# A change to a kernel

A Trainium2 kernel in raw Bass. Each change is traced through the code before it is run; then its result is given, and at the end why.

## The inputs

From the reference program:

~~~python
D_MODEL = 1024
BATCH = 1
SEQ = 512
DEPTH = 2
N_MEM = 256
N_HEADS = 4
HEAD_DIM = 64
BRANCH_W = N_HEADS * HEAD_DIM
N_BRANCH = 5
ROPE_THETA = 500000.0
ROT_64 = 16
ROT_32 = 8
Q_BLOCK = 128
IDX_HEADS = 8
IDX_DIM = 32
TOPK_MAX = 256
MOBA_BLOCK = 256
MOBA_TOPK = 3
MOBA_Q_CHUNK = 64
DIFF_DIM = 32
Q_LORA = 256
KV_LORA = 128
MLA_NOPE = 64
MLA_ROPE = 32
MLA_V = 64
DN_ALPHA = (2 * DEPTH) ** 0.25
DN_BETA = (8 * DEPTH) ** -0.25
LN_EPS = 1e-5
RMS_EPS = 1e-6
IN_LAYOUT = (
    ("a_q", BRANCH_W), ("a_k", BRANCH_W), ("a_v", BRANCH_W),
    ("i_q", IDX_HEADS * IDX_DIM), ("i_k", IDX_DIM), ("i_w", IDX_HEADS),
    ("b_q", BRANCH_W), ("b_k", BRANCH_W), ("b_v", BRANCH_W),
    ("c_q", BRANCH_W), ("c_k", BRANCH_W), ("c_v", BRANCH_W),
    ("d_cq", Q_LORA), ("d_ckv", KV_LORA), ("d_kr", MLA_ROPE),
    ("e_q", BRANCH_W),
    ("z", N_BRANCH * BRANCH_W),
    ("g", N_BRANCH * D_MODEL),
)
IN_WIDTH = sum(s for _, s in IN_LAYOUT)
def setup_inputs(seed: int = 0) -> dict:
    key = jax.random.key(seed)
    ks = jax.random.split(key, 16)
    f32 = jnp.float32
    def nrm(k, shape, scale):
        return jax.random.normal(k, shape, f32) * scale
    return {
        "x": nrm(ks[0], (BATCH, SEQ, D_MODEL), 1.0),
        "mem": nrm(ks[1], (BATCH, N_MEM, D_MODEL), 1.0),
        "ln0_g": 1.0 + nrm(ks[2], (D_MODEL,), 0.02),
        "ln0_b": nrm(ks[3], (D_MODEL,), 0.02),
        "w_in": nrm(ks[4], (DEPTH, D_MODEL, IN_WIDTH), D_MODEL ** -0.5),
        "mla_q_norm": 1.0 + nrm(ks[5], (DEPTH, Q_LORA), 0.02),
        "w_uq": nrm(ks[6], (DEPTH, Q_LORA, N_HEADS * (MLA_NOPE + MLA_ROPE)), Q_LORA ** -0.5),
        "mla_kv_norm": 1.0 + nrm(ks[7], (DEPTH, KV_LORA), 0.02),
        "w_ukv": nrm(ks[8], (DEPTH, KV_LORA, N_HEADS * (MLA_NOPE + MLA_V)), KV_LORA ** -0.5),
        "diff_lam": nrm(ks[9], (DEPTH, 4, DIFF_DIM), 0.1),
        "diff_norm": 1.0 + nrm(ks[10], (DEPTH, 2 * DIFF_DIM), 0.02),
        "w_mem_kv": nrm(ks[11], (DEPTH, D_MODEL, 2 * BRANCH_W), D_MODEL ** -0.5),
        "w_branch": nrm(ks[12], (DEPTH, N_BRANCH, BRANCH_W, D_MODEL), BRANCH_W ** -0.5 * DN_BETA),
        "w_out": nrm(ks[13], (DEPTH, D_MODEL, D_MODEL), D_MODEL ** -0.5 * DN_BETA),
        "ln_g": 1.0 + nrm(ks[14], (DEPTH, D_MODEL), 0.02),
        "ln_b": nrm(ks[15], (DEPTH, D_MODEL), 0.02),
    }
def setup_inputs(seed=0):
    import zlib
    import numpy as np
    out = dict(_drawn_inputs(seed))
    spreads = {}
    factors = {'mem': 7.104,
     'ln0_g': 2.775,
     'ln0_b': 2.668,
     'mla_q_norm': 8.0,
     'w_uq': 5.112,
     'mla_kv_norm': 8.0,
     'w_ukv': 3.924,
     'diff_lam': 8.0,
     'diff_norm': 8.0,
     'w_mem_kv': 6.735}
    for name, (base, spread) in spreads.items():
        noise = np.random.default_rng([zlib.crc32(name.encode()), seed]).standard_normal(out[name].shape)
        drawn = base * np.exp(spread * noise) if base else spread * noise
        out[name] = __import__('jax').numpy.asarray(drawn.astype(out[name].dtype))
    for name, factor in factors.items():
        out[name] = (out[name] * factor).astype(out[name].dtype)
    return out
~~~

## The kernel

This version passes the check below. Parts that the changes do not touch are left out, as marked.

~~~python
from contextlib import ExitStack
import numpy as np
import concourse.bass as bass
from concourse import mybir
F32 = mybir.dt.float32
F32R = mybir.dt.float32r
ALU = mybir.AluOpType
ACT = mybir.ActivationFunctionType
AX = mybir.AxisListType
P = 128
D = 1024
T = 512
DEPTH = 2
NT = T // P
KD = D // P
MEM = 256
NH = 4
HD = 64
BW = NH * HD
N_BRANCH = 5
IH, ID = 8, 32
TOPK = min(256, T // 4)
ROUNDS = TOPK // 8
QL, KVL = 256, 128
MR = 32
ROPE_THETA = 500000.0
ALPHA = (2 * DEPTH) ** 0.25
LN_EPS = 1e-5
RMS_EPS = 1e-6
MASKED = -1.0e30
TAKEN = -3.0e38
NAMES = [("a_q", BW), ("a_k", BW), ("a_v", BW), ("i_q", IH * ID), ("i_k", ID), ("i_w", IH),
         ("b_q", BW), ("b_k", BW), ("b_v", BW), ("c_q", BW), ("c_k", BW), ("c_v", BW),
         ("d_cq", QL), ("d_ckv", KVL), ("d_kr", MR), ("e_q", BW), ("z", N_BRANCH * BW), ("g", N_BRANCH * D)]
OFF = {}
# ... lines 36 to 39 left out
IN_WIDTH = _at
BRANCH = {b: i for i, b in enumerate("ABCDE")}
SCALE = {"A": HD ** -0.5, "B": HD ** -0.5, "C": (HD // 2) ** -0.5, "D": (HD + MR) ** -0.5, "E": HD ** -0.5}
UNITS = {"A": 16, "B": 16, "C": 32, "D": 16, "E": 16}
CHUNKS = {
# ... lines 45 to 54 left out
WIDTH = {c: sum(w for _, w in r) for c, r in CHUNKS.items()}
WIDTH["O0"] = WIDTH["O1"] = 512
ORDER = ["E", "IX", "A1", "A0", "gE0", "gE1", "B1", "B0", "gA0", "gA1", "C1", "C0", "D0", "D1",
         "gB0", "gB1", "gC0", "gC1", "gD0", "gD1", "O0", "O1"]
def att_steps(b):
    n = UNITS[b]
    out = []
    for i in range(n + 2):
        step = []
        if i >= 2:
            step.append(("V", b, i - 2))
        if 1 <= i <= n:
            step.append(("T", b, i - 1))
        if i < n:
            step.append(("S", b, i))
        out.append(step)
    return out
def plan():
    groups = [(c, kh, t) for c in ORDER for kh in range(2) for t in range(NT)]
    at = {g: i for i, g in enumerate(groups)}
    extra = [[] for _ in groups]
    def spread(steps, first, last):
        a, b = at[first], at[last]
        for i, s in enumerate(steps):
            extra[a + (i * (b - a + 1)) // len(steps)].extend(s)
    halves = [(c, kh) for c in ORDER for kh in range(2)]
    for i in range(1, len(halves)):
        c, kh = halves[i - 1]
        extra[at[(c, kh, 0)]].append(("split",) + halves[i])
        if c[0] == "g" and kh == 0:
            extra[at[(c, 0, 1)]].append(("splitb", c))
    start = [("mkv",), ("split", "E", 0), ("xj", 0, 0), ("xj", 0, 1), ("xj", 1, 0), ("xj", 1, 1)]
    extra[at[("E", 0, 0)]] += [("xj", 2, 0), ("xj", 2, 1)]
    extra[at[("E", 0, 1)]] += [("xj", 3, 0), ("xj", 3, 1)]
    spread([[("ej", t)] for t in range(NT)], ("E", 1, 1), ("IX", 0, 0))
    spread(att_steps("E"), ("IX", 0, 1), ("A0", 0, 3))
    spread([[("ixj", t)] for t in range(NT)], ("IX", 1, 1), ("A1", 0, 0))
    idx = [[("I", t, h)] for t in range(1, NT) for h in range(IH)]
    spread(idx, ("A1", 0, 1), ("A0", 1, 0))
    spread([[("qk", "A", t)] for t in range(NT)], ("A0", 1, 1), ("gE0", 0, 0))
    spread([[("yj", "E", t)] for t in range(NT)], ("gE0", 0, 0), ("gE0", 0, 3))
    rounds = [[("K", t, r)] for t in range(1, NT) for r in range(ROUNDS)] + [[("KB",)]]
    spread(rounds, ("A0", 1, 1), ("gE1", 1, 3))
    spread(att_steps("A"), ("B1", 0, 0), ("B0", 1, 0))
    spread([[("qk", "B", t)] for t in range(NT)], ("B0", 1, 1), ("gA0", 0, 0))
    spread([[("yj", "A", t)] for t in range(NT)], ("gA0", 0, 0), ("gA0", 0, 3))
    spread(att_steps("B"), ("gA0", 0, 1), ("gA1", 1, 2))
    spread([[("yj", "B", t)] for t in range(NT)], ("C1", 0, 0), ("C1", 0, 3))
    spread([[("qk", "C", t)] for t in range(NT)], ("C0", 1, 1), ("D0", 0, 0))
    spread(att_steps("C"), ("D0", 0, 1), ("gB1", 0, 3))
    spread([[("cj", t)] for t in range(NT)], ("D1", 0, 0), ("D1", 1, 1))
    spread([[("du", 0), ("du", 1)], [("dj", 0), ("du", 2)], [("dj", 1), ("du", 3)], [("dj", 2)], [("dj", 3)]],
           ("gB1", 1, 0), ("gC0", 0, 0))
    spread([[("yj", "C", t)] for t in range(NT)], ("gC0", 0, 0), ("gC0", 0, 3))
    spread(att_steps("D"), ("gC0", 0, 1), ("gC1", 1, 3))
    spread([[("yj", "D", t)] for t in range(NT)], ("gD0", 0, 0), ("gD0", 0, 3))
    spread([[("mj", t, 0), ("mj", t, 1)] for t in range(2)], ("gD1", 1, 2), ("gD1", 1, 3))
    extra[at[("O0", 0, 0)]] += [("mj", 2, 0), ("mj", 2, 1)]
    extra[at[("O0", 0, 1)]] += [("mj", 3, 0), ("mj", 3, 1)]
    steps = list(start)
    for g, more in zip(groups, extra):
        steps.append(("grp",) + g)
        steps += more
    return steps
PLAN = plan()
SPLITS = [(c, kh) for c in ORDER for kh in range(2)]
def loads():
    out = [("mk", 0), ("mk", 1)]
    for c in ORDER:
        out.append((c, 0))
        out.append((c, 1))
        if c[0] == "g":
            out.append(("wb", c))
        if c == "gB1":
            out.append(("du", 0))
    out.append(("ln", 0))
    return out
LOADS = loads()
NRAW, NW = 2, 2
assert len(LOADS) % NRAW == 0 and len(SPLITS) % NW == 0
C_MASK, C_ID = 0, T
C_ROPE = C_ID + P
R64, R32, RM = 0, 32, 48
ROPE_W = 48 + 2 * MR
C_LAM = C_ROPE + NT * ROPE_W
C_EPS = C_LAM + 2 * DEPTH
C_RE = C_EPS + 2
C_N = C_RE + 1
# ... lines 143 to 164 left out
    def __init__(self, sem, known):
        self.sem, self.n, self.base, self.known = sem, 0, 0, known
    def step(self, key, by=1):
        self.n += by
        self.known.setdefault(key, self.n - self.base if key[0] != "first" else self.n)
        return by
    def layer(self, layer):
        if layer == 1:
            self.known.setdefault("per_layer", self.n - self.base)
        if layer == 0:
            self.known["ahead"] = self.n
        self.base = self.n
    def at(self, layer, key):
        if key[0] == "first":
            return self.known.get(key, 1)
        return self.known.get("ahead", 0) + layer * self.known.get("per_layer", 0) + self.known.get(key, 1)
def build(nc, known, x, mem, ln0_g, ln0_b, w_in, mla_q_norm, w_uq, mla_kv_norm, w_ukv, diff_lam,
          diff_norm, w_mem_kv, w_branch, w_out, ln_g, ln_b, consts, out):
    with ExitStack() as ctx:
        def sb(name, shape, dt=F32):
            return ctx.enter_context(nc.sbuf_tensor(name, shape, dt))
        def tally(name):
            return Tally(ctx.enter_context(nc.semaphore(name)), known.setdefault(name, {}))
        X = sb("residual", [P, NT, D])
        XTH = sb("stationary_head", [P, KD, T], F32R)
        XTL = sb("stationary_rest", [P, KD, T], F32R)
        RAW = sb("raw_weights", [P, NRAW, 4 * 512])
        WH = sb("weights_head", [P, NW, 4 * 512], F32R)
        WL = sb("weights_rest", [P, NW, 4 * 512], F32R)
        WBH = sb("branch_weights_head", [P, 2, 512], F32R)
        WBL = sb("branch_weights_rest", [P, 2, 512], F32R)
        ST = sb("staged_features", [P, NT, 512])
        VZ = sb("values_and_gates", [P, 2, NT, 512])
        KC = sb("mla_keys", [P, 2, NH, HD + MR])
        QK = sb("queries_keys_T", [P, 4, T])
        QK2 = sb("queries_keys_T2", [P, 4, T])
        M = sb("merged", [P, NT, D])
        YTH = sb("branch_out_T_head", [P, 2, T], F32R)
        YTL = sb("branch_out_T_rest", [P, 2, T], F32R)
        SM = sb("probabilities", [P, 2, T])
        PT = sb("probabilities_T", [P, T])
        TH = sb("activated", [P, 2, 512])
        SC_W = [0, 0, 2 * P, 5 * P]
        SC = sb("index_scores", [P, 9 * P])
        IW = sb("index_weights", [P, NT, IH])
        MEMT = sb("memory_T", [P, KD, MEM])
        MKT = sb("memory_keys_T", [P, 2, MEM])
        MV = sb("memory_values", [P, 2, BW])
        PRM_N = QL + KVL + HD + 4 * ID
        PRM = sb("layer_norms", [P, PRM_N])
        CN = sb("consts_sb", [P, C_N])
        JNK = KC[:].rearrange("p a h c -> p (a h c)")[:, 0:QL]
        DS = sb("vector_scratch", [P, 512])
        DF = sb("diff_out", [P, BW])
        NMX = sb("max_of_scores", [P, 4])
        RS = sb("row_sums", [P, 2, 8])
        RI = sb("reciprocals", [P, 8])
        SS = sb("norm_sums", [P, 16])
        BN = sb("norm_stats", [P, 16])
        LAM = sb("lambdas", [P, 8])
        DN = sb("diff_norm_scaled", [P, HD])
        TOP = sb("top_eight", [P, 8])
        G = [ctx.enter_context(nc.psum_tensor(f"product{i}", [P, 512], F32)) for i in range(NT)]
        U = ctx.enter_context(nc.psum_tensor("branch_product", [P, 512], F32))
        S = ctx.enter_context(nc.psum_tensor("scores", [P, 512], F32))
        TP = ctx.enter_context(nc.psum_tensor("transposed", [P, 512], F32))
        O = ctx.enter_context(nc.psum_tensor("context", [P, 512], F32))
        raw = [tally(f"raw_loaded{i}") for i in range(NRAW)]
        prm_in = tally("norms_loaded")
        first_in = tally("consts_loaded")
        x_in = tally("x_loaded")
        stored = tally("stored")
        gemm = tally("product_done")
        u_done = tally("branch_product_done")
        s_done = tally("scores_done")
        t_done = tally("transposes_done")
        v_done = tally("context_done")
        m_done = tally("small_products_done")
        head = tally("head_split")
        act_out = tally("activated_ready")
        copied = tally("product_copied")
        exped = tally("probabilities_ready")
        moved = tally("transposed_moved")
        rooted = tally("root_ready")
        a_chain = tally("scalar_step")
        masked = tally("scores_masked")
        used = tally("activated_used")
        gated = tally("gates_ready")
        roped = tally("rotated")
        final = tally("branch_tile_ready")
        rest = tally("rest_of_stationary")
        summed = tally("squares_summed")
        residual = tally("residual_added")
        normed = tally("normed")
        v_chain = tally("vector_step")
        lo_done = tally("rest_split")
        every = [*raw, prm_in, first_in, x_in, stored, gemm, u_done, s_done, t_done, v_done, m_done, head,
                 act_out, copied, exped, moved, rooted, a_chain, masked, used, gated, roped, final, rest,
                 summed, residual, normed, v_chain, lo_done]
        def new_layer(mine, layer):
            for c in mine:
                c.layer(layer)
        ident = CN[:, C_ID:C_ID + P]
        def mask(w):
            return CN[:, C_MASK + T - w:C_MASK + T]
        def rope(t, off, half):
            at = C_ROPE + t * ROPE_W + off
            return CN[:, at:at + 2 * half], CN[:, at + 2 * half:at + 3 * half], CN[:, at + 3 * half:at + 4 * half]
        def raw_slot(item):
            return LOADS.index(item) % NRAW
        def w_slot(c, kh):
            return SPLITS.index((c, kh)) % NW
        def half_view(buf, slot, c):
            w = WIDTH[c]
            return buf[:, slot, 0:4 * w].rearrange("p (k n) -> p k n", k=4)
        def unit(b, u):
            per = 8 if b == "C" else 4
            t, j = u // per, u % per
            return t, j, MEM if b == "E" else (t + 1) * P
        def vz(b):
            return 0 if b in "AC" else 1
        def before(key_step):
            same = [s for s in PLAN if s[0] == key_step[0]]
            i = same.index(key_step)
            return same[i - 1] if i else None
        block = ctx.enter_context(nc.Block())
        @block.sync
        def _(sp):
            sp.dma_start(CN[:], consts).then_inc(first_in.sem, first_in.step(("first", "c"), 16))
            sp.dma_start(X[:], x[0].rearrange("(t p) d -> p t d", p=P)).then_inc(x_in.sem, x_in.step(("first", "x"), 16))
            sp.dma_start(RAW[:, 0, 0:D], ln0_g.partition_broadcast(P)).then_inc(raw[0].sem, raw[0].step(("first", 0), 16))
            sp.dma_start(RAW[:, 0, D:2 * D], ln0_b.partition_broadcast(P)).then_inc(raw[0].sem, raw[0].step(("first", 1), 16))
            sp.dma_start(RAW[:, 1, :].rearrange("p (t d) -> p t d", t=2),
                         mem[0].rearrange("(t p) d -> p t d", p=P)).then_inc(raw[1].sem, raw[1].step(("first", 0), 16))
            for L in range(DEPTH):
                new_layer([*raw, prm_in], L)
                for i, item in enumerate(LOADS):
# ... lines 302 to 308 left out
                    if old is None:
                        if s == 0:
                            sp.wait_ge(normed.sem, normed.at(0, ("first", NT - 1)))
                        else:
                            sp.wait_ge(t_done.sem, t_done.at(0, ("first", "mem", 3)))
                    elif old[0] == "mk":
                        sp.wait_ge(m_done.sem, m_done.at(Lo, ("mkv", old[1])))
                    elif old[0] == "du":
                        sp.wait_ge(m_done.sem, m_done.at(Lo, ("du", NT - 1)))
# ... lines 318 to 323 left out
                            sp.wait_ge(final.sem, final.at(L - 1, ("D", NT - 1)))
# ... lines 325 to 357 left out
            for t in range(NT):
                sp.wait_ge(normed.sem, normed.at(DEPTH - 1, ("t", t)))
                sp.dma_start(out[0, t * P:(t + 1) * P, :], X[:, t, :]).then_inc(stored.sem, stored.step(("first", t), 16))
            sp.wait_ge(stored.sem, stored.at(0, ("first", NT - 1)))
        @block.gpsimd
        def _(pool):
            for L in range(DEPTH):
                new_layer([lo_done], L)
                for step in PLAN:
                    if step[0] == "split":
                        item = step[1:]
                        pool.wait_ge(head.sem, head.at(L, item))
                        sw, sr, n = w_slot(*item), raw_slot(item), 4 * WIDTH[item[0]]
                        nc.gpsimd.tensor_tensor(WL[:, sw, 0:n], RAW[:, sr, 0:n], WH[:, sw, 0:n].bitcast(F32),
                                                ALU.subtract).then_inc(lo_done.sem, lo_done.step(item))
                    elif step[0] == "splitb":
                        item = ("wb", step[1])
                        pool.wait_ge(head.sem, head.at(L, item))
                        sr = raw_slot(item)
                        nc.gpsimd.tensor_tensor(WBL[:].rearrange("p k n -> p (k n)"), RAW[:, sr, 0:1024],
                                                WBH[:].rearrange("p k n -> p (k n)").bitcast(F32),
                                                ALU.subtract).then_inc(lo_done.sem, lo_done.step(item))
        @block.tensor
        def _(pe):
            freed = {}
            def claim(bank):
                if bank in freed:
                    c, L, key = freed.pop(bank)
                    pe.wait_ge(c.sem, c.at(L, key))
            def product3(dst, xh, xl, wh, wl, start, stop):
                nc.tensor.matmul(dst, xh, wh, start=start, stop=False)
                nc.tensor.matmul(dst, xh, wl, start=False, stop=False)
                return nc.tensor.matmul(dst, xl, wh, start=False, stop=stop)
            pe.wait_ge(first_in.sem, first_in.at(0, ("first", "c")))
            pe.wait_ge(raw[1].sem, raw[1].at(0, ("first", 0)))
            memv = RAW[:, 1, :].rearrange("p (t d) -> p t d", t=2)
            for j in range(4):
                for i in range(4):
                    k, t = 2 * j + i // 2, i % 2
                    last = nc.tensor.transpose(G[j][:, i * P:(i + 1) * P], memv[:, t, k * P:(k + 1) * P], ident)
                last.then_inc(t_done.sem, t_done.step(("first", "mem", j)))
                freed[f"G{j}"] = (moved, 0, ("first", j))
            for L in range(DEPTH):
                new_layer([gemm, u_done, s_done, t_done, v_done, m_done], L)
                for step in PLAN:
                    kind = step[0]
                    if kind == "grp":
                        _, c, kh, t = step
                        w = WIDTH[c]
                        if kh == 0:
                            claim(f"G{t}")
                        if c == "E" and kh == 0:
                            pe.wait_ge(rest.sem, rest.at(L, ("x", t, 1)))
                        if c[0] == "O" and kh == 0:
                            pe.wait_ge(rest.sem, rest.at(L, ("m", t, 1)))
                        if t == 0:
                            pe.wait_ge(lo_done.sem, lo_done.at(L, (c, kh)))
                        wh, wl = (half_view(b, w_slot(c, kh), c) for b in (WH, WL))
                        for k in range(4):
# ... lines 417 to 419 left out
                        last.then_inc(gemm.sem, gemm.step((c, kh, t)))
# ... lines 421 to 446 left out
                                pe.wait_ge(moved.sem, moved.at(0, ("first", j)))
# ... lines 448 to 459 left out
                            last.then_inc(m_done.sem, m_done.step(("mkv", kh)))
# ... lines 461 to 468 left out
                                pe.wait_ge(normed.sem, normed.at(0, ("first", t)))
# ... lines 470 to 492 left out
                            pe.wait_ge(copied.sem, copied.at(L, ("E", t)))
                            src, n, w = VZ[:, 1, t, :], 2, P
                        elif kind == "ixj":
                            pe.wait_ge(roped.sem, roped.at(L, ("IX", t)))
# ... lines 497 to 501 left out
                            pe.wait_ge(gated.sem, gated.at(L, ("D0", t)))
# ... lines 503 to 523 left out
                        pe.wait_ge(moved.sem, moved.at(L, ("cj", t)))
# ... lines 525 to 536 left out
                            pe.wait_ge(moved.sem, moved.at(L, ("ixj", t)))
# ... lines 538 to 549 left out
                                pe.wait_ge(copied.sem, copied.at(L, ("mkv", 3)))
# ... lines 551 to 583 left out
                        pe.wait_ge(moved.sem, moved.at(L, ("T", b, u)))
# ... lines 585 to 593 left out
        def _(act):
            th_n = [0]
            th_users = []
            def th_slot(L, key):
                n = th_n[0]
                if n >= 2:
                    Lo, ko = th_users[n - 2]
                    act.wait_ge(used.sem, used.at(Lo, ko))
                th_n[0] += 1
                th_users.append((L, key))
                return n % 2
            def copy(dst, src, scale=1.0):
                return nc.scalar.activation(dst, src, ACT.Copy, scale=scale)
            def chain(ins):
                ins.then_inc(a_chain.sem, a_chain.step(("n",)))
                act.wait_ge(a_chain.sem, a_chain.n)
            act.wait_ge(first_in.sem, first_in.at(0, ("first", "c")))
            for t in range(NT):
                act.wait_ge(summed.sem, summed.at(0, ("first", t)))
                nc.scalar.activation(SS[:, 8 + t:9 + t], BN[:, 4 * t + 1:4 * t + 2], ACT.Sqrt,
                                     bias=CN[:, C_EPS:C_EPS + 1]).then_inc(rooted.sem, rooted.step(("first", t)))
            for j in range(4):
                act.wait_ge(t_done.sem, t_done.at(0, ("first", "mem", j)))
                copy(MEMT[:, 2 * j:2 * j + 2, :], G[j][:].rearrange("p (k n) -> p k n", k=2)).then_inc(moved.sem, moved.step(("first", j)))
            for L in range(DEPTH):
                new_layer([head, act_out, copied, exped, moved, rooted, a_chain], L)
                for step in PLAN:
# ... lines 621 to 632 left out
                    elif kind == "splitb":
# ... lines 634 to 639 left out
                        elif L > 0:
                            act.wait_ge(u_done.sem, u_done.at(L - 1, ("gD1", NT - 1)))
                        copy(WBH[:].rearrange("p k n -> p (k n)"), RAW[:, raw_slot(item), 0:1024]).then_inc(head.sem, head.step(item))
                    elif kind == "mkv":
                        act.wait_ge(m_done.sem, m_done.at(L, ("mkv", 1)))
                        for j in range(2):
                            copy(MKT[:, j, :], G[j][:, 0:MEM]).then_inc(copied.sem, copied.step(("mkv", j)))
                        for j in range(2):
                            copy(MV[:, j, :], G[2 + j][:, 0:BW]).then_inc(copied.sem, copied.step(("mkv", 2 + j)))
# ... lines 649 to 701 left out
                    elif kind == "V":
                        _, b, u = step
                        t, j, w = unit(b, u)
                        if b == "C" and j == 7:
                            act.wait_ge(summed.sem, summed.at(L, ("Cn", t)))
                            nc.scalar.activation(SS[:, 4:8], SS[:, 0:4], ACT.Sqrt, scale=1.0 / HD,
                                                 bias=CN[:, C_RE:C_RE + 1]).then_inc(rooted.sem, rooted.step(("C", t)))
                    elif kind == "grp":
                        _, c, kh, t = step
                        if kh == 0:
                            continue
                        if c in ("A0", "B0", "C0"):
                            act.wait_ge(gemm.sem, gemm.at(L, (c, 1, t)))
                            copy(ST[:, t, :], G[t][:]).then_inc(copied.sem, copied.step((c, t)))
                        elif c == "IX":
# ... lines 717 to 735 left out
                                act.wait_ge(gated.sem, gated.at(L, ("D0", t - 1)))
# ... lines 737 to 739 left out
                                                 bias=CN[:, C_RE:C_RE + 1]).then_inc(rooted.sem, rooted.step(("D0", t)))
# ... lines 741 to 745 left out
                            act.wait_ge(summed.sem, summed.at(L, ("ln", t)))
                            nc.scalar.activation(SS[:, 12 + t:13 + t], BN[:, 4 * t + 1:4 * t + 2], ACT.Sqrt,
                                                 bias=CN[:, C_EPS + 1:C_EPS + 2]).then_inc(rooted.sem, rooted.step(("ln", t)))
        @block.vector
        def _(dve):
            th_n = [0]
            latest = []
            def note(tally, key):
                latest[:] = [tally, tally.n + 1]
                return tally.step(key)
            def settle():
                if latest:
                    dve.wait_ge(latest[0].sem, latest[1])
            def chain(ins):
                ins.then_inc(v_chain.sem, v_chain.step(("n",)))
                dve.wait_ge(v_chain.sem, v_chain.n)
            def rotate(xv, heads, half, t, off, ticks):
# ... lines 763 to 773 left out
                else:
                    ins.then_inc(roped.sem, note(roped, ticks))
            def layer_norm(t, stats_key, root_key, root_at, gb, L, done_key):
                for j in range(2):
                    chain(nc.vector.bn_stats(DS[:, 6 * j:6 * j + 6], X[:, t, j * 512:(j + 1) * 512]))
                nc.vector.bn_aggr(BN[:, 4 * t:4 * t + 2], DS[:, 0:12]).then_inc(summed.sem, note(summed, stats_key))
                dve.wait_ge(rooted.sem, rooted.at(L, root_key))
                chain(nc.vector.reciprocal(RI[:, 0:1], SS[:, root_at:root_at + 1]))
                chain(nc.vector.tensor_scalar(X[:, t, :], X[:, t, :], BN[:, 4 * t:4 * t + 1], RI[:, 0:1], ALU.subtract, ALU.mult))
                chain(nc.vector.tensor_tensor(X[:, t, :], X[:, t, :], gb[:, 0:D], ALU.mult))
                nc.vector.tensor_tensor(X[:, t, :], X[:, t, :], gb[:, D:2 * D], ALU.add).then_inc(normed.sem, note(normed, done_key))
            dve.wait_ge(first_in.sem, first_in.at(0, ("first", "c")))
            dve.wait_ge(x_in.sem, x_in.at(0, ("first", "x")))
            dve.wait_ge(raw[0].sem, raw[0].at(0, ("first", 1)))
            for t in range(NT):
                layer_norm(t, ("first", t), ("first", t), 8 + t, RAW[:, 0, :], 0, ("first", t))
            for L in range(DEPTH):
                new_layer([masked, used, gated, roped, final, rest, summed, residual, normed, v_chain], L)
                for step in PLAN:
                    kind = step[0]
                    settle()
                    if kind in ("xj", "mj"):
                        _, t, j = step
                        dve.wait_ge(moved.sem, moved.at(L, step))
                        bank = TP if j == 0 else O
                        q = slice(t * P, (t + 1) * P)
# ... lines 800 to 822 left out
                            dve.wait_ge(used.sem, used.at(L, ("I", t, h - 1)))
# ... lines 824 to 849 left out
                    elif kind == "V":
# ... lines 851 to 862 left out
                        if b == "C" and j == 7:
# ... lines 864 to 869 left out
                                                    RI[:].unsqueeze(2).to_broadcast([P, 8, HD]), ALU.mult).then_inc(summed.sem, note(summed, ("C", t)))
                            dve.wait_ge(summed.sem, summed.at(L, ("C", t)))
# ... lines 872 to 877 left out
                            dve.wait_ge(rooted.sem, rooted.at(L, ("C", t)))
                            chain(nc.vector.reciprocal(RI[:, 0:4], SS[:, 4:8]))
                            chain(nc.vector.tensor_tensor(df, df, RI[:, 0:4].unsqueeze(2).to_broadcast([P, NH, HD]), ALU.mult))
                            chain(nc.vector.tensor_tensor(df, df, DN[:].unsqueeze(1).to_broadcast([P, NH, HD]), ALU.mult))
                            nc.vector.tensor_tensor(z, z, DF[:], ALU.mult).then_inc(final.sem, note(final, (b, t)))
                    elif kind == "grp":
                        _, c, kh, t = step
                        if kh == 0:
                            continue
                        if c in ("A0", "B0"):
                            dve.wait_ge(copied.sem, copied.at(L, (c, t)))
                            rotate(ST[:, t, :].rearrange("p (h c) -> p h c", h=8), 8, 8, t, R64, (c, t))
                        elif c == "C0":
# ... lines 891 to 920 left out
                            dve.wait_ge(rooted.sem, rooted.at(L, ("D0", t)))
# ... lines 922 to 942 left out
                        elif c[0] == "O":
# ... lines 944 to 948 left out
                            if cc == 1:
                                dve.wait_ge(residual.sem, residual.at(L, (c, t)))
                                if t == 0:
                                    rw = raw[raw_slot(("ln", 0))]
                                    dve.wait_ge(rw.sem, rw.at(L, ("ln", 0)))
                                layer_norm(t, ("ln", t), ("ln", t), 12 + t, RAW[:, raw_slot(("ln", 0)), :], L, ("t", t))
_INS = ["x", "mem", "ln0_g", "ln0_b", "w_in", "mla_q_norm", "w_uq", "mla_kv_norm", "w_ukv", "diff_lam",
        "diff_norm", "w_mem_kv", "w_branch", "w_out", "ln_g", "ln_b"]
def kernel(**inputs):
    import numpy as _np
    import concourse.bacc as _bacc
    from concourse import mybir as _mybir
    from concourse.bass_utils import run_bass_kernel_spmd as _run
    arrays = {f"in_{name}_dram": _np.ascontiguousarray(inputs[name]) for name in _INS}
    arrays["shape_constants_dram"] = constants()
    known = {}
    for _ in range(2):
        nc = _bacc.Bacc("TRN2", target_bir_lowering=False, num_devices=1)
        args = [nc.dram_tensor(name, a.shape, _mybir.dt.from_np(a.dtype), kind="ExternalInput").ap()
                for name, a in arrays.items()]
        args.append(nc.dram_tensor("out_0_dram", (1, T, D), _mybir.dt.float32, kind="ExternalOutput").ap())
        build(nc, known, *args)
    r = _run(nc, [arrays], core_ids=[0])
    return r.results[0]["out_0_dram"]
~~~

## The check

Each version is built for the chip and then run in the instruction-level simulator with its race detector on. The run must end, and the outputs must be finite and agree with the reference within bounds. A version can fail by a data race, a semaphore race, a deadlock, NaN or inf, wrong values, a read of memory that it has not written, or a refusal by the build. The simulator fills memory that was never written with NaN and refuses most reads of bytes that still belong to an earlier tile. The race detector takes semaphore waits and drains, with what follows from them, as order. Queue order serves between TensorE's matmuls and transposes, except in the row-tile case below; on another engine it does not order a compute instruction's write after an earlier compute instruction's read, whatever the distance. It also counts as data races, when nothing orders them, two engines on one PSUM bank and 32-partition quadrant, reads included; two matmuls from different row tiles of one tiling mode into one bank and quadrant; and two Pool instructions in which different Q7 cores both read or both write the same 16 partitions, the cores being counted from each operand's start partition. A wait on an engine's compute instruction covers its earlier compute instructions. Most reads of SBUF or PSUM bytes last written under another tensor's name are refused, padding included.

## Change 1, to the kernel above

~~~diff
--- before.py
+++ after.py
@@ -54,63 +54,68 @@
         CHUNKS[f"g{_b}{_c}"] = [(OFF["g"] + BRANCH[_b] * D + _c * 512, 512)]
 WIDTH = {c: sum(w for _, w in r) for c, r in CHUNKS.items()}
 WIDTH["O0"] = WIDTH["O1"] = 512
-ORDER = ["E", "IX", "A1", "A0", "gE0", "gE1", "B1", "B0", "gA0", "gA1", "C1", "C0", "D0", "D1",
+ORDER = ["IX", "E", "A1", "A0", "gE0", "gE1", "B1", "B0", "gA0", "gA1", "C0", "C1", "D0", "D1",
          "gB0", "gB1", "gC0", "gC1", "gD0", "gD1", "O0", "O1"]
+LAG_T, LAG_V = 2, 3
 def att_steps(b):
     n = UNITS[b]
     out = []
-    for i in range(n + 2):
-        step = []
-        if i >= 2:
-            step.append(("V", b, i - 2))
-        if 1 <= i <= n:
-            step.append(("T", b, i - 1))
-        if i < n:
-            step.append(("S", b, i))
-        out.append(step)
+    for i in range(n + LAG_V):
+        first = [("S", b, i)] if i < n else []
+        if 0 <= i - LAG_V < n:
+            first.insert(0, ("V", b, i - LAG_V))
+        second = [("T", b, i - LAG_T)] if 0 <= i - LAG_T < n else []
+        out += [[x for x in first if x[0] == "V"] + second, [x for x in first if x[0] == "S"]]
     return out
 def plan():
-    groups = [(c, kh, t) for c in ORDER for kh in range(2) for t in range(NT)]
+    groups = [(c, kh, t, part) for c in ORDER for kh in range(2) for t in range(NT) for part in range(2)]
     at = {g: i for i, g in enumerate(groups)}
     extra = [[] for _ in groups]
     def spread(steps, first, last):
-        a, b = at[first], at[last]
+        a, b = at[first + (0,)], at[last + (1,)]
         for i, s in enumerate(steps):
             extra[a + (i * (b - a + 1)) // len(steps)].extend(s)
     halves = [(c, kh) for c in ORDER for kh in range(2)]
     for i in range(1, len(halves)):
         c, kh = halves[i - 1]
-        extra[at[(c, kh, 0)]].append(("split",) + halves[i])
+        extra[at[(c, kh, 0, 0)]].append(("split",) + halves[i])
         if c[0] == "g" and kh == 0:
-            extra[at[(c, 0, 1)]].append(("splitb", c))
-    start = [("mkv",), ("split", "E", 0), ("xj", 0, 0), ("xj", 0, 1), ("xj", 1, 0), ("xj", 1, 1)]
-    extra[at[("E", 0, 0)]] += [("xj", 2, 0), ("xj", 2, 1)]
-    extra[at[("E", 0, 1)]] += [("xj", 3, 0), ("xj", 3, 1)]
-    spread([[("ej", t)] for t in range(NT)], ("E", 1, 1), ("IX", 0, 0))
-    spread(att_steps("E"), ("IX", 0, 1), ("A0", 0, 3))
-    spread([[("ixj", t)] for t in range(NT)], ("IX", 1, 1), ("A1", 0, 0))
+            extra[at[(c, 0, 1, 0)]].append(("splitb", c))
+    start = [("mkv",), ("split", ORDER[0], 0), ("xj", 0, 0), ("xj", 0, 1), ("xj", 1, 0), ("xj", 1, 1)]
+    extra[at[(ORDER[0], 0, 0, 1)]] += [("xj", 2, 0), ("xj", 2, 1)]
+    extra[at[(ORDER[0], 0, 1, 1)]] += [("xj", 3, 0), ("xj", 3, 1)]
+    def tiles(*kind):
+        return [[kind + (t,)] for t in range(NT)]
+    spread(tiles("ixj"), ("IX", 1, 1), ("E", 0, 0))
     idx = [[("I", t, h)] for t in range(1, NT) for h in range(IH)]
-    spread(idx, ("A1", 0, 1), ("A0", 1, 0))
-    spread([[("qk", "A", t)] for t in range(NT)], ("A0", 1, 1), ("gE0", 0, 0))
-    spread([[("yj", "E", t)] for t in range(NT)], ("gE0", 0, 0), ("gE0", 0, 3))
+    spread(idx, ("E", 0, 1), ("A1", 1, 3))
     rounds = [[("K", t, r)] for t in range(1, NT) for r in range(ROUNDS)] + [[("KB",)]]
-    spread(rounds, ("A0", 1, 1), ("gE1", 1, 3))
-    spread(att_steps("A"), ("B1", 0, 0), ("B0", 1, 0))
-    spread([[("qk", "B", t)] for t in range(NT)], ("B0", 1, 1), ("gA0", 0, 0))
-    spread([[("yj", "A", t)] for t in range(NT)], ("gA0", 0, 0), ("gA0", 0, 3))
-    spread(att_steps("B"), ("gA0", 0, 1), ("gA1", 1, 2))
-    spread([[("yj", "B", t)] for t in range(NT)], ("C1", 0, 0), ("C1", 0, 3))
-    spread([[("qk", "C", t)] for t in range(NT)], ("C0", 1, 1), ("D0", 0, 0))
-    spread(att_steps("C"), ("D0", 0, 1), ("gB1", 0, 3))
-    spread([[("cj", t)] for t in range(NT)], ("D1", 0, 0), ("D1", 1, 1))
+    spread(rounds[:ROUNDS], ("E", 1, 3), ("A1", 0, 3))
+    spread(rounds[ROUNDS:2 * ROUNDS], ("A1", 1, 0), ("A0", 1, 0))
+    spread(rounds[2 * ROUNDS:], ("A0", 1, 1), ("B1", 0, 1))
+    spread(tiles("ej"), ("E", 1, 1), ("A1", 0, 0))
+    spread(att_steps("E"), ("A1", 0, 1), ("A0", 1, 3))
+    spread(tiles("qk", "A"), ("A0", 1, 1), ("gE0", 0, 0))
+    spread(tiles("yj", "E"), ("gE0", 0, 1), ("gE0", 1, 0))
+    spread(att_steps("A"), ("B1", 0, 1), ("B0", 1, 0))
+    spread(tiles("qk", "B"), ("B0", 1, 1), ("gA0", 0, 0))
+    spread(tiles("yj", "A"), ("gA0", 0, 0), ("gA0", 0, 3))
+    spread(att_steps("B"), ("gA0", 0, 1), ("gA1", 1, 3))
+    spread(tiles("yj", "B"), ("C0", 0, 0), ("C0", 0, 3))
+    spread(tiles("qk", "C"), ("C0", 1, 1), ("C1", 0, 0))
+    spread(att_steps("C"), ("C1", 1, 1), ("gB1", 0, 3))
+    spread(tiles("cj"), ("D1", 0, 0), ("D1", 1, 1))
     spread([[("du", 0), ("du", 1)], [("dj", 0), ("du", 2)], [("dj", 1), ("du", 3)], [("dj", 2)], [("dj", 3)]],
            ("gB1", 1, 0), ("gC0", 0, 0))
-    spread([[("yj", "C", t)] for t in range(NT)], ("gC0", 0, 0), ("gC0", 0, 3))
+    spread(tiles("yj", "C"), ("gC0", 0, 0), ("gC0", 0, 3))
     spread(att_steps("D"), ("gC0", 0, 1), ("gC1", 1, 3))
-    spread([[("yj", "D", t)] for t in range(NT)], ("gD0", 0, 0), ("gD0", 0, 3))
+    spread(tiles("yj", "D"), ("gD0", 0, 0), ("gD0", 0, 3))
     spread([[("mj", t, 0), ("mj", t, 1)] for t in range(2)], ("gD1", 1, 2), ("gD1", 1, 3))
-    extra[at[("O0", 0, 0)]] += [("mj", 2, 0), ("mj", 2, 1)]
-    extra[at[("O0", 0, 1)]] += [("mj", 3, 0), ("mj", 3, 1)]
+    extra[at[("O0", 0, 0, 1)]] += [("mj", 2, 0), ("mj", 2, 1)]
+    extra[at[("O0", 0, 1, 1)]] += [("mj", 3, 0), ("mj", 3, 1)]
+    extra[at[("O1", 1, 1, 1)]] += [("l1", 0)]
+    extra[at[("O1", 1, 2, 1)]] += [("l1", 1), ("l2", 0)]
+    extra[at[("O1", 1, 3, 1)]] += [("l1", 2), ("l2", 1), ("l1", 3), ("l2", 2), ("l2", 3)]
     steps = list(start)
     for g, more in zip(groups, extra):
         steps.append(("grp",) + g)
@@ -207,6 +212,8 @@
         SC_W = [0, 0, 2 * P, 5 * P]
         SC = sb("index_scores", [P, 9 * P])
         IW = sb("index_weights", [P, NT, IH])
+        LN_IN = VZ[:, 0, :, :].rearrange("p t n -> p (t n)")
+        MEM_IN = VZ[:, 1, :, :].rearrange("p t n -> p (t n)").rearrange("p (t d) -> p t d", t=2)
         MEMT = sb("memory_T", [P, KD, MEM])
         MKT = sb("memory_keys_T", [P, 2, MEM])
         MV = sb("memory_values", [P, 2, BW])
@@ -232,7 +239,9 @@
         raw = [tally(f"raw_loaded{i}") for i in range(NRAW)]
         prm_in = tally("norms_loaded")
         first_in = tally("consts_loaded")
-        x_in = tally("x_loaded")
+        x_in = [tally(f"x_loaded{t}") for t in range(NT)]
+        mem_in = tally("memory_loaded")
+        ln_in = tally("first_norm_loaded")
         stored = tally("stored")
         gemm = tally("product_done")
         u_done = tally("branch_product_done")
@@ -246,6 +255,7 @@
         exped = tally("probabilities_ready")
         moved = tally("transposed_moved")
         rooted = tally("root_ready")
+        scaled = tally("residual_scaled")
         a_chain = tally("scalar_step")
         masked = tally("scores_masked")
         used = tally("activated_used")
@@ -255,12 +265,13 @@
         rest = tally("rest_of_stationary")
         summed = tally("squares_summed")
         residual = tally("residual_added")
+        v_chain = tally("vector_step")
+        gained = tally("gain_applied")
+        lo_done = tally("rest_split")
         normed = tally("normed")
-        v_chain = tally("vector_step")
-        lo_done = tally("rest_split")
-        every = [*raw, prm_in, first_in, x_in, stored, gemm, u_done, s_done, t_done, v_done, m_done, head,
+        every = [*raw, prm_in, first_in, *x_in, mem_in, ln_in, stored, gemm, u_done, s_done, t_done, v_done, m_done, head,
                  act_out, copied, exped, moved, rooted, a_chain, masked, used, gated, roped, final, rest,
-                 summed, residual, normed, v_chain, lo_done]
+                 summed, residual, normed, scaled, gained, v_chain, lo_done]
         def new_layer(mine, layer):
             for c in mine:
                 c.layer(layer)
@@ -291,11 +302,12 @@
         @block.sync
         def _(sp):
             sp.dma_start(CN[:], consts).then_inc(first_in.sem, first_in.step(("first", "c"), 16))
-            sp.dma_start(X[:], x[0].rearrange("(t p) d -> p t d", p=P)).then_inc(x_in.sem, x_in.step(("first", "x"), 16))
-            sp.dma_start(RAW[:, 0, 0:D], ln0_g.partition_broadcast(P)).then_inc(raw[0].sem, raw[0].step(("first", 0), 16))
-            sp.dma_start(RAW[:, 0, D:2 * D], ln0_b.partition_broadcast(P)).then_inc(raw[0].sem, raw[0].step(("first", 1), 16))
-            sp.dma_start(RAW[:, 1, :].rearrange("p (t d) -> p t d", t=2),
-                         mem[0].rearrange("(t p) d -> p t d", p=P)).then_inc(raw[1].sem, raw[1].step(("first", 0), 16))
+            sp.dma_start(MEM_IN, mem[0].rearrange("(t p) d -> p t d", p=P)).then_inc(mem_in.sem, mem_in.step(("first", "m"), 16))
+            for t in range(NT):
+                sp.dma_start(X[:, t, :], x[0, t * P:(t + 1) * P, :]).then_inc(x_in[t].sem, x_in[t].step(("first", t), 16))
+                if t == 0:
+                    sp.dma_start(LN_IN[:, 0:D], ln0_g.partition_broadcast(P)).then_inc(ln_in.sem, ln_in.step(("first", 0), 16))
+                    sp.dma_start(LN_IN[:, D:2 * D], ln0_b.partition_broadcast(P)).then_inc(ln_in.sem, ln_in.step(("first", 1), 16))
             for L in range(DEPTH):
                 new_layer([*raw, prm_in], L)
                 for i, item in enumerate(LOADS):
@@ -307,10 +319,7 @@
                     else:
                         old, Lo = None, 0
                     if old is None:
-                        if s == 0:
-                            sp.wait_ge(normed.sem, normed.at(0, ("first", NT - 1)))
-                        else:
-                            sp.wait_ge(t_done.sem, t_done.at(0, ("first", "mem", 3)))
+                        pass
                     elif old[0] == "mk":
                         sp.wait_ge(m_done.sem, m_done.at(Lo, ("mkv", old[1])))
                     elif old[0] == "du":
@@ -361,9 +370,16 @@
             sp.wait_ge(stored.sem, stored.at(0, ("first", NT - 1)))
         @block.gpsimd
         def _(pool):
+            def offset(L, t, key, b):
+                pool.wait_ge(gained.sem, gained.at(L, key))
+                nc.gpsimd.tensor_tensor(X[:, t, :], X[:, t, :], b, ALU.add).then_inc(normed.sem, normed.step(key))
+            for t in range(NT):
+                offset(0, t, ("first", t), LN_IN[:, D:2 * D])
             for L in range(DEPTH):
-                new_layer([lo_done], L)
+                new_layer([lo_done, normed], L)
                 for step in PLAN:
+                    if step[0] == "l2":
+                        offset(L, step[1], ("t", step[1]), RAW[:, raw_slot(("ln", 0)), D:2 * D])
                     if step[0] == "split":
                         item = step[1:]
                         pool.wait_ge(head.sem, head.at(L, item))
@@ -389,12 +405,11 @@
                 nc.tensor.matmul(dst, xh, wl, start=False, stop=False)
                 return nc.tensor.matmul(dst, xl, wh, start=False, stop=stop)
             pe.wait_ge(first_in.sem, first_in.at(0, ("first", "c")))
-            pe.wait_ge(raw[1].sem, raw[1].at(0, ("first", 0)))
-            memv = RAW[:, 1, :].rearrange("p (t d) -> p t d", t=2)
+            pe.wait_ge(mem_in.sem, mem_in.at(0, ("first", "m")))
             for j in range(4):
                 for i in range(4):
                     k, t = 2 * j + i // 2, i % 2
-                    last = nc.tensor.transpose(G[j][:, i * P:(i + 1) * P], memv[:, t, k * P:(k + 1) * P], ident)
+                    last = nc.tensor.transpose(G[j][:, i * P:(i + 1) * P], MEM_IN[:, t, k * P:(k + 1) * P], ident)
                 last.then_inc(t_done.sem, t_done.step(("first", "mem", j)))
                 freed[f"G{j}"] = (moved, 0, ("first", j))
             for L in range(DEPTH):
@@ -402,21 +417,23 @@
                 for step in PLAN:
                     kind = step[0]
                     if kind == "grp":
-                        _, c, kh, t = step
+                        _, c, kh, t, part = step
                         w = WIDTH[c]
-                        if kh == 0:
+                        if kh == 0 and part == 0:
                             claim(f"G{t}")
-                        if c == "E" and kh == 0:
+                        if c == ORDER[0] and kh == 0:
                             pe.wait_ge(rest.sem, rest.at(L, ("x", t, 1)))
                         if c[0] == "O" and kh == 0:
                             pe.wait_ge(rest.sem, rest.at(L, ("m", t, 1)))
-                        if t == 0:
+                        if t == 0 and part == 0:
                             pe.wait_ge(lo_done.sem, lo_done.at(L, (c, kh)))
                         wh, wl = (half_view(b, w_slot(c, kh), c) for b in (WH, WL))
-                        for k in range(4):
+                        for k in range(2 * part, 2 * part + 2):
                             kk = 4 * kh + k
                             last = product3(G[t][:, 0:w], XTH[:, kk, t * P:(t + 1) * P], XTL[:, kk, t * P:(t + 1) * P],
                                             wh[:, k, :], wl[:, k, :], kk == 0, kk == KD - 1)
+                        if part == 0:
+                            continue
                         last.then_inc(gemm.sem, gemm.step((c, kh, t)))
                         if kh == 1:
                             if c in ("A0", "B0", "C0", "IX"):
@@ -607,16 +624,21 @@
             def chain(ins):
                 ins.then_inc(a_chain.sem, a_chain.step(("n",)))
                 act.wait_ge(a_chain.sem, a_chain.n)
+            def normalize(L, t, key):
+                act.wait_ge(summed.sem, summed.at(L, key + ("scale",)))
+                nc.scalar.activation(X[:, t, :], X[:, t, :], ACT.Identity, bias=BN[:, 4 * t + 3:4 * t + 4],
+                                     scale=BN[:, 4 * t + 2:4 * t + 3]).then_inc(scaled.sem, scaled.step(key))
             act.wait_ge(first_in.sem, first_in.at(0, ("first", "c")))
             for t in range(NT):
                 act.wait_ge(summed.sem, summed.at(0, ("first", t)))
-                nc.scalar.activation(SS[:, 8 + t:9 + t], BN[:, 4 * t + 1:4 * t + 2], ACT.Sqrt,
+                nc.scalar.activation(SS[:, 12 + t:13 + t], BN[:, 4 * t + 1:4 * t + 2], ACT.Sqrt,
                                      bias=CN[:, C_EPS:C_EPS + 1]).then_inc(rooted.sem, rooted.step(("first", t)))
+                normalize(0, t, ("first", t))
             for j in range(4):
                 act.wait_ge(t_done.sem, t_done.at(0, ("first", "mem", j)))
                 copy(MEMT[:, 2 * j:2 * j + 2, :], G[j][:].rearrange("p (k n) -> p k n", k=2)).then_inc(moved.sem, moved.step(("first", j)))
             for L in range(DEPTH):
-                new_layer([head, act_out, copied, exped, moved, rooted, a_chain], L)
+                new_layer([head, act_out, copied, exped, moved, rooted, scaled, a_chain], L)
                 for step in PLAN:
                     kind = step[0]
                     if kind == "split":
@@ -640,6 +662,8 @@
                         elif L > 0:
                             act.wait_ge(u_done.sem, u_done.at(L - 1, ("gD1", NT - 1)))
                         copy(WBH[:].rearrange("p k n -> p (k n)"), RAW[:, raw_slot(item), 0:1024]).then_inc(head.sem, head.step(item))
+                    elif kind == "l1":
+                        normalize(L, step[1], ("t", step[1]))
                     elif kind == "mkv":
                         act.wait_ge(m_done.sem, m_done.at(L, ("mkv", 1)))
                         for j in range(2):
@@ -707,8 +731,8 @@
                             nc.scalar.activation(SS[:, 4:8], SS[:, 0:4], ACT.Sqrt, scale=1.0 / HD,
                                                  bias=CN[:, C_RE:C_RE + 1]).then_inc(rooted.sem, rooted.step(("C", t)))
                     elif kind == "grp":
-                        _, c, kh, t = step
-                        if kh == 0:
+                        _, c, kh, t, part = step
+                        if kh == 0 or part == 0:
                             continue
                         if c in ("A0", "B0", "C0"):
                             act.wait_ge(gemm.sem, gemm.at(L, (c, 1, t)))
@@ -773,26 +797,40 @@
                     chain(ins)
                 else:
                     ins.then_inc(roped.sem, note(roped, ticks))
-            def layer_norm(t, stats_key, root_key, root_at, gb, L, done_key):
+            def stats(t, key):
                 for j in range(2):
                     chain(nc.vector.bn_stats(DS[:, 6 * j:6 * j + 6], X[:, t, j * 512:(j + 1) * 512]))
-                nc.vector.bn_aggr(BN[:, 4 * t:4 * t + 2], DS[:, 0:12]).then_inc(summed.sem, note(summed, stats_key))
+                nc.vector.bn_aggr(BN[:, 4 * t:4 * t + 2], DS[:, 0:12]).then_inc(summed.sem, note(summed, key))
+            def scale(L, t, root_key, key):
                 dve.wait_ge(rooted.sem, rooted.at(L, root_key))
-                chain(nc.vector.reciprocal(RI[:, 0:1], SS[:, root_at:root_at + 1]))
-                chain(nc.vector.tensor_scalar(X[:, t, :], X[:, t, :], BN[:, 4 * t:4 * t + 1], RI[:, 0:1], ALU.subtract, ALU.mult))
-                chain(nc.vector.tensor_tensor(X[:, t, :], X[:, t, :], gb[:, 0:D], ALU.mult))
-                nc.vector.tensor_tensor(X[:, t, :], X[:, t, :], gb[:, D:2 * D], ALU.add).then_inc(normed.sem, note(normed, done_key))
+                chain(nc.vector.reciprocal(BN[:, 4 * t + 2:4 * t + 3], SS[:, 12 + t:13 + t]))
+                nc.vector.scalar_tensor_tensor(out=BN[:, 4 * t + 3:4 * t + 4], in0=BN[:, 4 * t:4 * t + 1], scalar=-1.0,
+                                               in1=BN[:, 4 * t + 2:4 * t + 3], op0=ALU.mult,
+                                               op1=ALU.mult).then_inc(summed.sem, note(summed, key + ("scale",)))
+            def gain(L, t, key, g):
+                dve.wait_ge(scaled.sem, scaled.at(L, key))
+                nc.vector.tensor_tensor(X[:, t, :], X[:, t, :], g, ALU.mult).then_inc(gained.sem, note(gained, key))
             dve.wait_ge(first_in.sem, first_in.at(0, ("first", "c")))
-            dve.wait_ge(x_in.sem, x_in.at(0, ("first", "x")))
-            dve.wait_ge(raw[0].sem, raw[0].at(0, ("first", 1)))
             for t in range(NT):
-                layer_norm(t, ("first", t), ("first", t), 8 + t, RAW[:, 0, :], 0, ("first", t))
+                dve.wait_ge(x_in[t].sem, x_in[t].at(0, ("first", t)))
+                settle()
+                stats(t, ("first", t))
+                scale(0, t, ("first", t), ("first", t))
+                if t > 0:
+                    gain(0, t - 1, ("first", t - 1), LN_IN[:, 0:D])
+                else:
+                    dve.wait_ge(ln_in.sem, ln_in.at(0, ("first", 1)))
+            gain(0, NT - 1, ("first", NT - 1), LN_IN[:, 0:D])
             for L in range(DEPTH):
-                new_layer([masked, used, gated, roped, final, rest, summed, residual, normed, v_chain], L)
+                new_layer([masked, used, gated, roped, final, rest, summed, residual, gained, v_chain], L)
                 for step in PLAN:
                     kind = step[0]
                     settle()
-                    if kind in ("xj", "mj"):
+                    if kind == "l1":
+                        scale(L, step[1], ("ln", step[1]), ("t", step[1]))
+                    elif kind == "l2":
+                        gain(L, step[1], ("t", step[1]), RAW[:, raw_slot(("ln", 0)), 0:D])
+                    elif kind in ("xj", "mj"):
                         _, t, j = step
                         dve.wait_ge(moved.sem, moved.at(L, step))
                         bank = TP if j == 0 else O
@@ -881,8 +919,8 @@
                             chain(nc.vector.tensor_tensor(df, df, DN[:].unsqueeze(1).to_broadcast([P, NH, HD]), ALU.mult))
                             nc.vector.tensor_tensor(z, z, DF[:], ALU.mult).then_inc(final.sem, note(final, (b, t)))
                     elif kind == "grp":
-                        _, c, kh, t = step
-                        if kh == 0:
+                        _, c, kh, t, part = step
+                        if kh == 0 or part == 0:
                             continue
                         if c in ("A0", "B0"):
                             dve.wait_ge(copied.sem, copied.at(L, (c, t)))
@@ -951,7 +989,7 @@
                                 if t == 0:
                                     rw = raw[raw_slot(("ln", 0))]
                                     dve.wait_ge(rw.sem, rw.at(L, ("ln", 0)))
-                                layer_norm(t, ("ln", t), ("ln", t), 12 + t, RAW[:, raw_slot(("ln", 0)), :], L, ("t", t))
+                                stats(t, ("ln", t))
 _INS = ["x", "mem", "ln0_g", "ln0_b", "w_in", "mla_q_norm", "w_uq", "mla_kv_norm", "w_ukv", "diff_lam",
         "diff_norm", "w_mem_kv", "w_branch", "w_out", "ln_g", "ln_b"]
 def kernel(**inputs):
~~~

### Trace

1. Hunks in order.
 - `ORDER`: IX before E, C0 before C1. `att_steps`: lags 2 and 3. Groups gain `part`; the spreads are re-timed; `l1`/`l2` are added.
 - `LN_IN` = VZ slot 0 and `MEM_IN` = VZ slot 1. New semaphores are `x_in[4]`, `mem_in`, `ln_in`, `scaled`, `gained`; `normed` moves to Pool.
 - Sync: the first loads go to VZ and X[t]; the `old is None` waits are removed.
 - Pool: `offset`. PE: two k values per part, and `MEM_IN` transposes. ACT: `normalize`, root in SS[12+t]. DVE: `stats`, `scale`, `gain`.

2. Shapes. VZ slot 0 holds 4*512 = 2048 = 2D elements, so `LN_IN` fits exactly. `MEM_IN` is [P,2,1024], the same bytes of slot 1. BN is [P,16] and its highest new column is 4*3+3 = 15. SS column 12+3 = 15 also fits. SBUF does not grow. All new operands are fp32 in SBUF, so Pool touches no PSUM. The ScalarE page gives `func(scale*in+bias)` with [128,1] pointers for scale and bias, which `normalize` uses.

3. First norm, t=0. DVE waits `x_in[0]`=16, runs chained `bn_stats`, and `bn_aggr` makes `summed`=1. ACT waits 1, Sqrt makes `rooted`=1. DVE waits for it, writes BN[2] by a chained reciprocal, then BN[3] = -mean*r, and `summed`=2. ACT waits ("first",0,"scale")=2 and scales X[0], `scaled`=1. DVE then waits `ln_in`=32, the full count of both DMAs. At t=1 it settles, makes `summed` 3 and 4, then `gain(0)` waits `scaled`=1. At t=3 the last `gain` follows the loop and waits `scaled`=4. Is BN[0] safe to read by the second DVE op? The `rooted` wait follows `bn_aggr`'s increment. No wait is circular.

4. Pool waits `gained`=t+1, then adds b. Is its read of LN_IN[D:2D] ordered after the DMA? DVE's `ln_in` wait precedes every `gain`, so `gained` carries it. `normed` runs 1..4 before `new_layer([lo_done, normed], 0)` stores ahead=4. `gained` and `scaled` are in the DVE and ACT layer lists, also with ahead=4. `summed` has 8 ahead. Keys starting with "first" use absolute n, including the "scale" ones.

5. Who overwrites VZ first? Slot 1 is written by the E copies on ACT, whose queue earlier waited `t_done` mem 3, after all `MEM_IN` reads. Slot 0 receives A1 after its gemm. That follows IX groups waiting `rest` ("x",t,1) for t=0..3, which follow the X transposes; printed line 461-468 waits `normed` ("first",t). Thus all four Pool reads and DVE reads precede it. The bytes are VZ's own name.

6. Removed RAW waits: layer 0's two RAW slots now have no earlier reader or writer, so `pass` leaves nothing unguarded. The norm load at the end is in slot 1 by the even-length assertion. The branch that guards its reuse is left out; `normed` still increments after the last read of it, now on Pool.

7. End of layer. At O1(1,1): stats 1, then `l1 0`, for which ACT's root 0 was issued one tile earlier. At (1,2): stats 2, `l1 1`, `l2 0` waits `scaled` 0. At (1,3): stats 3, scale 2, gain 1, scale 3, gain 2, gain 3. ACT's order is root 3, normalize 2, normalize 3. Each wait is served by the same plan step on another engine or by an earlier one. Pool's `l2 t` waits `gained`, then the next layer's split follows. Output DMAs wait `normed` ("t",t), the final writer.

8. DS reuse: stats t+1 writes DS after the previous `bn_aggr`. In the first loop `rooted` proves it finished; later `settle` waits `summed`. When `gain` follows `scale`, `latest` holds the later instruction, which covers the earlier one.

9. Split groups. Part 0 runs k=0,1 and part 1 runs k=2,3. `start` is kk==0, in kh 0 part 0, and `stop` is kk==7. Each G bank holds one accumulation, so interleaved matmuls in other banks do not clear its bits. xj 2 sits after (0,0,1), before (0,2,0); xj 3 after (0,1,1), before (0,3,0). mj 2 and 3 likewise precede their O0 tiles.

10. Attention lag. Order is V(i-3), T(i-2), S(i). SM slot u%2: PE issues T(u-2)'s transposes before S(u)'s matmul, and DVE waits for that matmul's `s_done` before it writes the slot. PT: V(u-1) precedes T(u) on PE, so the `t_done` wait covers it. RS: the tile t last V is at 4t+6, V(4t+4) at 4t+7, S(4t+8) at 4t+8, still in that order.

11. Does qk A overwrite E's queries? E has 38 lists over 30 sub-groups starting at index 2 of A1. S(E,15) is list 31: 31*30//38 = 24, index 26, which is A0(1,1,0). qk A 0 lands on the same group but is appended later. PE issues S15 first, so a wait on that transposition covers it. E's T and V steps then overlap qk A. The transpose destination is left out; ixj has the same `src, n, w` form and already overlapped E's open context bank.

12. Index work. I(1,7) is at E index 10, K1 starts at 14. I(2,7) is at 2+15*30//24 = 20, K2 starts at 24. I(3,7) is at 30, K3 starts at 42. TOPK=128 gives 16 rounds. K3 plus KB is 17 lists over 42 groups from 42; KB is at 42+39 = 81, and S(A,0) starts at 82. Scores are complete before each selection, and the mask before its use.

13. C and E tails. V(E,15), list 36, is at A0(1,3,0), before yj E. yj E 3 is at gE0(1,0,0), before its tile 0 finishes at (1,0,1). C's V(0) is list 6: 6*62//70 = 5, index 31, after C1(1,0,1) at index 25. yj B at C0 precedes D1's rewrite of VZ slot 1. qk B ended at gA0, before C0 rewrites ST; qk C ends before D0 does.

14. Weighing. No printed line leads to a fault. The riskiest new access is VZ as a landing buffer, closed by `rest` waits and the mem `t_done` waits. What remains is in unseen ordering waits tied to the old plan. The forecast is a pass.

Verdict before the run: it passes the check (chance of passing: 77 in 100).

### Result

The version passed the check.

## Why change 1 passed

A near version failed with a semaphore race:

~~~text
SemaphoreRace: DVE (I-10826) waits for semaphore $104 x_loaded >= 16, which can be met by SP (I-54) (incremented it to 16) and also by SP (I-59) (incremented it to 64): on hardware the wait may pass after either.
~~~

From that version to this one:

~~~diff
--- before.py
+++ after.py
@@ -240,5 +240,5 @@
         prm_in = tally("norms_loaded")
         first_in = tally("consts_loaded")
-        x_in = tally("x_loaded")
+        x_in = [tally(f"x_loaded{t}") for t in range(NT)]
         mem_in = tally("memory_loaded")
         ln_in = tally("first_norm_loaded")
@@ -270,5 +270,5 @@
         lo_done = tally("rest_split")
         normed = tally("normed")
-        every = [*raw, prm_in, first_in, x_in, mem_in, ln_in, stored, gemm, u_done, s_done, t_done, v_done, m_done, head,
+        every = [*raw, prm_in, first_in, *x_in, mem_in, ln_in, stored, gemm, u_done, s_done, t_done, v_done, m_done, head,
                  act_out, copied, exped, moved, rooted, a_chain, masked, used, gated, roped, final, rest,
                  summed, residual, normed, scaled, gained, v_chain, lo_done]
@@ -305,5 +305,5 @@
             sp.dma_start(MEM_IN, mem[0].rearrange("(t p) d -> p t d", p=P)).then_inc(mem_in.sem, mem_in.step(("first", "m"), 16))
             for t in range(NT):
-                sp.dma_start(X[:, t, :], x[0, t * P:(t + 1) * P, :]).then_inc(x_in.sem, x_in.step(("first", t), 16))
+                sp.dma_start(X[:, t, :], x[0, t * P:(t + 1) * P, :]).then_inc(x_in[t].sem, x_in[t].step(("first", t), 16))
                 if t == 0:
                     sp.dma_start(LN_IN[:, 0:D], ln0_g.partition_broadcast(P)).then_inc(ln_in.sem, ln_in.step(("first", 0), 16))
@@ -813,5 +813,5 @@
             dve.wait_ge(first_in.sem, first_in.at(0, ("first", "c")))
             for t in range(NT):
-                dve.wait_ge(x_in.sem, x_in.at(0, ("first", t)))
+                dve.wait_ge(x_in[t].sem, x_in[t].at(0, ("first", t)))
                 settle()
                 stats(t, ("first", t))
~~~

The easiest place to break was the split load of `X`. One DMA became four, all in flight with no wait between them, and DVE starts on tile 0 before the others need to have landed.

In the near version all four incremented one `x_loaded`, and DVE waited for 16, 32, 48 and 64 in turn. The message names the first wait, `>= 16`: SP (I-54) can meet it, and so can SP (I-59), whose increment brings the count to 64. The DMA page gives the reason. A DMA's 16 counts come from engines that finish independently, so with two DMAs in flight on one semaphore the later one's early counts can fill the earlier one's total. `bn_stats` could then read a tile that has not fully landed; that effect on this kernel was not run on a chip.

Here `x_in = [tally(f"x_loaded{t}") for t in range(NT)]` gives each load its own semaphore. `x_in[t].at(0, ("first", t))` is always 16, the full count of a single DMA. The gain and offset loads still share `ln_in`, but the only wait on it is for 32, the sum of both, which no partial mix reaches.

The rule comes from the message and the DMA page.

The trace in hindsight. The forecast was right. Step 3 came closest, with "DVE waits `x_in[0]`=16" and `ln_in`=32, "the full count of both DMAs", but it never asked whether loads in flight could meet each other's wait, so the decisive risk was not closed as a question. One false reference: step 5 says "printed line 461-468 waits `normed`"; that marker covers left-out lines, and the wait is the printed line after it. The schedule counts recomputed in steps 11 to 13 hold: groups 26, 10, 20, 30, 81 and 31. Steps 6, 10 and 11 rested partly on left-out lines: RAW reuse, the probability slots and the transpose destinations. The pass settles those doubts for the simulator only.

To carry over. When one DMA is split into several that are in flight together, check that each wait for a part has a semaphore of its own, or that a shared semaphore is waited on only for the sum of all of them.
